# A change to a kernel

A Trainium2 kernel in raw Bass. Each change is traced through the code before it is run; then its result is given, and at the end why.

## The inputs

From the reference program:

~~~python
D_MODEL = 1024
BATCH = 1
SEQ = 512
DEPTH = 2
GRID_W = 64
CTX_LEN = 256
N_GROUPS = 4
HEADS = 4
HEAD_DIM = D_MODEL // (N_GROUPS * HEADS)
MIX_WIDTH = N_GROUPS * HEADS * HEAD_DIM
NA_WIN_R = 8
NA_WIN_C = 16
MLA_Q_LORA = 3 * D_MODEL // 16
MLA_KV_LORA = D_MODEL // 8
MLA_NOPE = HEAD_DIM
MLA_ROPE = HEAD_DIM // 2
MLA_V = HEAD_DIM
SWA_HKV = 2
SWA_GROUP = HEADS // SWA_HKV
SWA_WINDOW = 128
DIFF_DH = HEAD_DIM // 2
D_FF = 4 * D_MODEL
BLK = 128
ROPE_BASE = 10000.0
EPS = 1e-6
NEG_INF = -1e30
IN_SIZES = (
    HEADS * HEAD_DIM, HEADS * HEAD_DIM, HEADS * HEAD_DIM,
    MLA_Q_LORA, MLA_KV_LORA, MLA_ROPE,
    HEADS * HEAD_DIM, SWA_HKV * HEAD_DIM, SWA_HKV * HEAD_DIM,
    HEADS * 2 * DIFF_DH, HEADS * 2 * DIFF_DH, HEADS * HEAD_DIM,
)
IN_COLS = sum(IN_SIZES)
kernel_name = 'hybrid_parallel_heads_dit_block'
_drawn_inputs = setup_inputs
def setup_inputs(seed: int = 0) -> dict:
    key = jax.random.key(seed)
    ks = jax.random.split(key, 21)
    f32 = jnp.float32
    def nrm(k, shape, scale):
        return jax.random.normal(k, shape, f32) * scale
    def gain(k, shape):
        return 1.0 + 0.05 * jax.random.normal(k, shape, f32)
    return {
        'x': nrm(ks[0], (BATCH, SEQ, D_MODEL), 1.0),
        'c': nrm(ks[1], (BATCH, D_MODEL), 1.0),
        'ctx': nrm(ks[2], (BATCH, CTX_LEN, D_MODEL), 1.0),
        'c_ctx': nrm(ks[3], (D_MODEL,), 1.0),
        'w_ada': nrm(ks[4], (DEPTH, D_MODEL, 6 * D_MODEL), 0.5 * D_MODEL ** -0.5),
        'b_ada': nrm(ks[5], (DEPTH, 6 * D_MODEL), 0.02),
        'norm_attn_g': gain(ks[6], (DEPTH, D_MODEL)),
        'w_in': nrm(ks[7], (DEPTH, D_MODEL, IN_COLS), D_MODEL ** -0.5),
        'na_rpb': nrm(ks[8], (DEPTH, HEADS, 2 * NA_WIN_R - 1, 2 * NA_WIN_C - 1), 0.1),
        'mla_q_norm_g': gain(ks[9], (DEPTH, MLA_Q_LORA)),
        'mla_w_uq': nrm(ks[10], (DEPTH, MLA_Q_LORA, HEADS * (MLA_NOPE + MLA_ROPE)), MLA_Q_LORA ** -0.5),
        'mla_kv_norm_g': gain(ks[11], (DEPTH, MLA_KV_LORA)),
        'mla_w_ukv': nrm(ks[12], (DEPTH, MLA_KV_LORA, HEADS * (MLA_NOPE + MLA_V)), MLA_KV_LORA ** -0.5),
        'swa_sink': nrm(ks[13], (DEPTH, HEADS), 0.5),
        'diff_lambda': nrm(ks[14], (DEPTH, 4, DIFF_DH), 0.1),
        'diff_norm_g': gain(ks[15], (DEPTH, HEAD_DIM)),
        'w_out': nrm(ks[16], (DEPTH, MIX_WIDTH, D_MODEL), MIX_WIDTH ** -0.5),
        'norm_mlp_g': gain(ks[17], (DEPTH, D_MODEL)),
        'w_up': nrm(ks[18], (DEPTH, D_MODEL, D_FF), D_MODEL ** -0.5),
        'w_down': nrm(ks[19], (DEPTH, D_FF, D_MODEL), D_FF ** -0.5),
        'final_norm_g': gain(ks[20], (D_MODEL,)),
    }
def setup_inputs(seed=0):
    import zlib
    import numpy as np
    out = dict(_drawn_inputs(seed))
    spreads = {}
    factors = {'norm_attn_g': 7.021,
     'na_rpb': 8.0,
     'mla_q_norm_g': 8.0,
     'mla_w_uq': 2.81,
     'mla_kv_norm_g': 8.0,
     'swa_sink': 8.0,
     'diff_lambda': 3.496,
     'diff_norm_g': 7.517}
    for name, (base, spread) in spreads.items():
        noise = np.random.default_rng([zlib.crc32(name.encode()), seed]).standard_normal(out[name].shape)
        drawn = base * np.exp(spread * noise) if base else spread * noise
        out[name] = jnp.asarray(drawn.astype(out[name].dtype))
    for name, factor in factors.items():
        out[name] = (out[name] * factor).astype(out[name].dtype)
    return out
~~~

## The kernel

This version passes the check below. Parts that the changes do not touch are left out, as marked.

~~~python
from contextlib import ExitStack
import numpy as np
import concourse.bass as bass
from concourse import mybir
P = 128
D = 1024
KT = D // P
S, C = 512, 256
TOK = S + C
DEPTH = 2
HEADS, DH = 4, 64
GRID_W = 64
NA_COLS = 16
QLORA, KVLORA, ROPE = 192, 128, 32
NCHUNK = 32
NQ = 4
CPQ = NCHUNK // NQ
NADA = 6 * KT
ACOLS = 512
AHC = 6 * D // ACOLS
AKB = D // (2 * P)
EPS = 1e-6
NEG = -1e30
LOWEST = -3.0e38
ROPE_BASE = 10000.0
LAM_INIT = [0.8 - 0.6 * float(np.exp(-0.3 * l)) for l in range(DEPTH)]
GROUPS = "ACBD"
TILES = {
# ... lines 29 to 34 left out
NIN = 19
MIX0 = {"A": 0, "B": 2, "C": 4, "D": 6}
SCALE = {"A": DH ** -0.5, "B": (DH + ROPE) ** -0.5, "C": DH ** -0.5, "D": (DH // 2) ** -0.5}
V_BADA, V_GATTN, V_GMLP, V_GQ, V_GKV, V_DNG, V_SINK, V_LAM = 0, 48, 56, 64, 66, 67, 68, 72
V_LEN = 72 + 128
M_ID, M_ONES, M_BONES, M_P64, M_P32, M_REP, M_RROT = range(7)
RAW, WR, ZR, PR = 3, 3, 3, 4
LAG = 3
F32 = mybir.dt.float32
F32R = mybir.dt.float32r
ALU = mybir.AluOpType
ACT = mybir.ActivationFunctionType
AXX = mybir.AxisListType.X
def segs(width):
    return [(0, S)] + ([(S, C)] if width > S else [])
class Step:
    def __init__(self, kind=None, acc=None, b=None, br=None, c=None, col=None, comps=None, done=None, first=None,
                 g=None, gin=None, h=None, hb=None, hi=None, hs=None, i=None, j=None, job=None, jobs=None, kt=None,
                 l=None, last=None, lo=None, loc=None, m=None, mix=None, mul=None, n=None, pieces=None, qlo=None,
# ... lines 54 to 56 left out
        self.kind = kind
# ... lines 58 to 63 left out
        self.done = done
# ... lines 65 to 75 left out
        self.kt = kt
        self.l = l
        self.last = last
# ... lines 79 to 96 left out
        self.tr = tr
        self.tu = tu
# ... lines 99 to 104 left out
        self.which = which
# ... lines 106 to 111 left out
class Plan:
    def __init__(self):
        self.n = {}
        self.raw = []
        self.raw_free = []
        self.big_free = []
        self.t_free = []
        self.o_free = []
        self.z_free = [[] for _ in range(ZR)]
        self.nz = 0
        self.steps = []
        self.build()
    def tick(self, name):
        self.n[name] = self.n.get(name, 0) + 1
        return self.n[name]
    def add(self, kind, **kw):
        s = Step(kind=kind, **kw)
        self.steps.append(s)
        return s
    def big(self):
        self.big_free.append(None)
        return len(self.big_free) - 1, self.tick("big_ready")
    def tbank(self):
        self.t_free.append(None)
        return len(self.t_free) - 1, self.tick("t_ready")
    def wblock(self, name, l, idx):
        b = Step(i=self.tick("split_done"))
        b.source = (name, l, idx)
        return b
    def hilo(self):
        return self.tick("hi_done"), self.tick("lo_done")
    def ada(self, l, count, where, double=False):
        for _ in range(count):
            i = self.ada_next[l]
            if i >= AHC * AKB:
                return
            self.ada_next[l] += 1
            if not double:
                self.ada_sum()
            s = self.add("ada", l=l, i=i, j=i // AKB, kt=2 * (i % AKB))
            s.where, s.par = where, (s.j % 2 if double else 1)
            s.part = self.tick("ada_part")
            s.lo_before = self.n.get("lo_done", 0)
            if double:
                self.ada_sum()
            if i % AKB == AKB - 1:
                self.ada_pending = s
    def ada_sum(self):
        s, self.ada_pending = self.ada_pending, None
        if s is None:
            return
        tu, tr = self.tbank()
        done = self.tick("ada_done")
        self.t_free[tu] = ("ada_done", done)
        for t in range(ACOLS // P):
            self.ada_at[s.l, s.j * (ACOLS // P) + t] = done
        a = self.add("adasum", l=s.l, j=s.j, tu=tu, tr=tr, done=done)
        a.where, a.par, a.part = s.where, s.par, s.part
    def ssq(self, m, width):
        a = self.tick("sq_done")
        d = self.tick("acc_done") if m else None
        self.add("ssq", m=m, width=width, sq=a, acc=d).pool = False
    def stat(self, width):
        su, br = self.big()
        std = self.tick("std_done")
        self.big_free[su] = ("std_done", std)
        self.add("stat", width=width, su=su, br=br, std=std, acc=self.n["acc_done"])
        return std
    def norm(self, l, which, width, std):
        hs = []
        for _ in range(KT):
            if which == "final":
                hs.append(self.tick("y_done"))
            else:
                t = self.tick("t_done")
                hs.append((t, *self.hilo()))
        self.h_at = hs
        self.z_free = [[] for _ in range(ZR)]
        self.add("norm", l=l, which=which, width=width, std=std, hs=hs)
    def zslot(self):
        z = self.nz % ZR
        self.nz += 1
        w, self.z_free[z] = self.z_free[z], []
        return z, w
    def inproj(self, l, g, last):
        self.nz = 0
        self.gin += {"A": 0, "C": 2, "B": 3, "D": 0}[g]
# ... lines 199 to 255 left out
        self.t_free[s.krot[0]] = ("rope_done", s.krope)
# ... lines 257 to 275 left out
        self.t_free[s.qrot[0]] = ("rope_done", s.qmul)
# ... lines 277 to 355 left out
    def mlp(self, l):
        width = TOK if l < DEPTH - 1 else S
        for qd in range(NQ):
            us = []
            for c in range(CPQ):
# ... lines 361 to 367 left out
                hi, lo = self.hilo()
                us.append(lo)
                b.end = br
                self.add("up", l=l, b=b, c=c, su=su, br=br, relu=relu, u2=u2, hi=hi, lo=lo, width=width, hs=self.h_at)
            if qd == 0:
                self.ada_sum()
            for m in range(KT):
                if l + 1 < DEPTH:
                    self.ada(l + 1, 1, "gs")
                b = self.wblock("down", l, qd * KT + m)
                su, br = self.big()
                x = self.tick("x_done")
                self.big_free[su] = ("x_done", x)
                b.end = br
                self.add("down", l=l, b=b, m=m, su=su, br=br, x=x, us=us, width=width)
                if qd == NQ - 1:
                    self.ssq(m, width)
                    self.steps[-1].after = x
        self.ada_sum()
    def build(self):
        self.nu = 0
        self.gin = 0
        self.ada_next = [0] * DEPTH
        self.ada_at = {}
        self.ada_pending = None
        self.last_out = None
        for m in range(KT):
            self.ssq(m, TOK)
            self.steps[-1].after, self.steps[-1].pool = None, True
        std = self.stat(TOK)
        self.ada(0, 4 * AKB, "pb", double=True)
        self.ada_sum()
        for l in range(DEPTH):
            self.norm(l, "attn", TOK, std)
            st = None
            for g in GROUPS:
                self.inproj(l, g, st)
                st = self.attention(l, g)
            self.outproj(l, st)
            width = TOK if l < DEPTH - 1 else S
            self.norm(l, "mlp", width, self.stat(width))
            self.mlp(l)
            std = self.stat(width)
        self.norm(DEPTH - 1, "final", S, std)
        for s in self.steps:
            s.pair, s.paired = None, False
        for n, s in enumerate(self.steps):
            if s.kind == "norm" and s.which != "final":
                a, b = [u for u in self.steps[n + 1:] if u.kind in ("in", "up")][0:2]
                a.pair, b.paired = b, True
        blocks = [s.b for s in self.steps if s.kind in ("in", "out", "up", "down")]
        users = [s for s in self.steps if s.kind in ("in", "out", "up", "down")]
        for s in self.steps:
            s.ahead = []
        for i, s in enumerate(users):
            s.ahead = [] if i == 0 else blocks[i + 2:i + 3]
        first_norm = [s for s in self.steps if s.kind == "norm"][0]
        first_norm.ahead = blocks[0:3]
        for b in blocks:
            b.before = blocks[b.i - 1 - WR].end if b.i > WR else 0
        for s in self.steps:
            if s.kind == "ada":
                s.n = len(self.raw)
                self.raw.append(("ada", s.l, s.i))
                self.raw_free.append(("ada_part", s.part))
            for b in s.ahead:
                b.n = len(self.raw)
                self.raw.append(b.source)
                self.raw_free.append(("split_done", b.i))
            s.loads = len(self.raw)
    def outproj(self, l, st):
        g = st.g
        width = TOK if l < DEPTH - 1 else S
        for hb in range(2):
            b = self.wblock("out", l, MIX0[g] + hb)
            uses = []
            for mm in range(4):
                su, br = self.big()
                x = self.tick("x_done")
                self.big_free[su] = ("x_done", x)
                uses.append(Step(m=4 * hb + mm, su=su, br=br, x=x))
            b.end = uses[-1].br
            self.add("out", l=l, g=g, b=b, hb=hb, uses=uses, width=width, mix=st.mix[1])
            if g == GROUPS[-1]:
                for u in uses:
                    self.ssq(u.m, width)
                    self.steps[-1].after = u.x
            self.last_out = uses[-1].br
def build_program(nc, xt, cvec, vecs, gfin, mats, rope, maskna, masksw, rpb, wuq, wukv,
                  w_ada, w_in, w_out, w_up, w_down, out):
    plan = Plan()
    dram = {"ada": w_ada, "in": w_in, "out": w_out, "up": w_up, "down": w_down}
    steps = plan.steps
    with ExitStack() as ctx:
        def sb(name, shape, dt=F32):
            return ctx.enter_context(nc.sbuf_tensor(name, shape, dt))
# ... lines 464 to 466 left out
        pt = sb("pt", [P, 2, 6, 2 * P], F32R)
        raw = sb("raw", [P, RAW, D])
        w_hi, w_lo = sb("w_hi", [P, WR, D], F32R), sb("w_lo", [P, WR, D], F32R)
        z = sb("z", [P, ZR, TOK])
        gs = sb("gs", [P, 2048])
        pb = sb("pb", [P, PR, TOK])
        mix_hi, mix_lo = sb("mix_hi", [P, 2, TOK], F32R), sb("mix_lo", [P, 2, TOK], F32R)
        rt = sb("rt", [P, 2, S])
        mt = sb("mt", [P, 7, P])
        mna = sb("mna", [P, GRID_W])
        zeros = sb("zeros", [P, C])
        vec = sb("vec", [P, DEPTH, V_LEN])
        gf = sb("gf", [P, KT])
        cv, cs = sb("cv", [P, KT, 2]), sb("cs", [P, KT, 2])
        ada = sb("ada", [P, DEPTH, NADA, 2])
        amul = sb("amul", [P, KT, 2])
        otmp = sb("otmp", [DH, 2, 2 * P])
        col = sb("col", [P, 8, 8])
        eps = sb("eps", [P, 1])
        lam = sb("lam", [P, 8])
        nsink = sb("nsink", [P, HEADS])
        dgain = sb("dgain", [P, 1])
        MX, MX2, NM, L, ES, R, RL = range(7)
        big = [ctx.enter_context(nc.psum_tensor(f"big{i}", [P, 1024], F32)) for i in range(2)]
        tb = [ctx.enter_context(nc.psum_tensor(f"tb{i}", [P, 512], F32)) for i in range(2)]
        ob = [ctx.enter_context(nc.psum_tensor(f"ob{i}", [P, 512], F32)) for i in range(2)]
        def semaphore(name):
            return ctx.enter_context(nc.semaphore(name))
        acc_done = semaphore("acc_done")
        ada_done = semaphore("ada_done")
        ada_part = semaphore("ada_part")
        bias_done = semaphore("bias_done")
        big_ready = semaphore("big_ready")
        cexp_done = semaphore("cexp_done")
        cn_done = semaphore("cn_done")
        const_in = semaphore("const_in")
        diff_done = semaphore("diff_done")
        dve_step = semaphore("dve_step")
        exp_done = semaphore("exp_done")
        group_in = semaphore("group_in")
        half_done = semaphore("half_done")
        hi_done = semaphore("hi_done")
        hi_split = semaphore("hi_split")
        lam_dot = semaphore("lam_dot")
        lam_exp = semaphore("lam_exp")
        ln_done = semaphore("ln_done")
        lo_done = semaphore("lo_done")
        mix_done = semaphore("mix_done")
        mix_half = semaphore("mix_half")
        nmax_done = semaphore("nmax_done")
        o_ready = semaphore("o_ready")
        osum_done = semaphore("osum_done")
        pnorm_done = semaphore("pnorm_done")
        r_done = semaphore("r_done")
        relu_done = semaphore("relu_done")
        rope_done = semaphore("rope_done")
        silu_done = semaphore("silu_done")
        split_done = semaphore("split_done")
        sq_done = semaphore("sq_done")
        std_done = semaphore("std_done")
        t_done = semaphore("t_done")
        t_ready = semaphore("t_ready")
        u2_done = semaphore("u2_done")
        x_done = semaphore("x_done")
        x_in = semaphore("x_in")
        y_done = semaphore("y_done")
        z_done = semaphore("z_done")
        zeros_done = semaphore("zeros_done")
        raw_in = [semaphore(f"raw_in{i}") for i in range(RAW)]
        bias_in = [semaphore(f"bias_in{i}") for i in range(2)]
        out_done = [semaphore(f"out_done{i}") for i in range(PR)]
        sems = {"split_done": split_done, "t_ready": t_ready, "lo_done": lo_done, "z_done": z_done, "exp_done": exp_done,
                "bias_done": bias_done, "x_done": x_done, "relu_done": relu_done, "std_done": std_done,
                "rope_done": rope_done, "ada_done": ada_done, "ada_part": ada_part,
                "mix_done": mix_done}
        block = ctx.enter_context(nc.Block())
        def big_free(use):
            name, value = plan.big_free[use - 2]
            return sems[name], value
        def t_free(use):
            name, value = plan.t_free[use - 2]
            return sems[name], value
        def qk(slot, part):
            return arena[:, 2 * slot + part, :]
        vals = arena[:, 12:16, :].rearrange("p a b -> p (a b)").rearrange(
            "p (t h s d) -> p t h s d", t=6, h=HEADS, s=2)
        def ada_acc(s, v):
            k = 2 * s.par + v
            return pb[:, k, 0:ACOLS] if s.where == "pb" else gs[:, k * ACOLS:(k + 1) * ACOLS]
        def as32(ap):
            return ap.bitcast(F32)
        attns = [s for s in steps if s.kind == "attn"]
        group_no = {}
        for k, s in enumerate(attns):
            group_no[s.l, s.g] = k
        @block.sync
        def _(sp):
            for dst, src in ((vec[:, :, :], vecs), (gf[:, :], gfin), (cv[:, :, :], cvec),
                             (mt[:, :, :], mats), (mna[:, :], maskna)):
                sp.dma_start(dst, src).then_inc(const_in, 16)
            at = 0
            def blocks_until(n):
                nonlocal at
                while at < n:
                    name, l, idx = plan.raw[at]
                    if at >= RAW:
                        freed_by, value = plan.raw_free[at - RAW]
                        sp.wait_ge(sems[freed_by], value)
                    sp.dma_start(raw[:, at % RAW, :], dram[name][l, idx]).then_inc(raw_in[at % RAW], 16)
                    at += 1
            blocks_until(2)
            sp.dma_start(x[:, :, :], xt).then_inc(x_in, 16)
            for s in steps:
                blocks_until(s.loads)
                if s.kind == "in":
                    if s.first:
# ... lines 583 to 585 left out
                        if s.g == "A":
                            if s.l:
                                sp.wait_ge(ada_done, plan.ada_at[s.l, NADA - 1])
                            for h in range(2):
                                sp.dma_start(gs[:, h * 1024:(h + 1) * 1024], rpb[s.l, h]).then_inc(bias_in[h], 16)
# ... lines 591 to 597 left out
                if s.kind == "attn" and s.g == "A":
                    for h in range(2, HEADS):
                        sp.wait_ge(bias_done, max(u.bias[1] for u in s.units if u.h == h - 2 and u.biased))
                        sp.dma_start(gs[:, (h - 2) * 1024:(h - 1) * 1024], rpb[s.l, h]).then_inc(bias_in[h - 2], 16)
                if s.kind == "norm" and s.which == "final":
# ... lines 603 to 608 left out
        def _(pool):
            def split_lo(b):
                pool.wait_ge(hi_split, b.i)
                sl = (b.i - 1) % WR
                pool.tensor_tensor(w_lo[:, sl, :], raw[:, b.n % RAW, :], as32(w_hi[:, sl, :]), ALU.subtract).then_inc(split_done, 1)
            for s in steps:
                if s.kind == "ssq" and s.pool:
# ... lines 616 to 622 left out
                if s.kind == "attn" and s.g != "D":
# ... lines 624 to 626 left out
                    for t in range(2):
                        pool.wait_ge(osum_done, max(j.sum for j in s.jobs if j.h // 2 == t))
                        zz = z[:, t, 0:width]
                        pool.tensor_copy(mix_hi[:, t, 0:width], zz).then_inc(mix_half, 1)
# ... lines 631 to 633 left out
        def _(act):
            def hi_copy(dst, src, value):
                act.activation(dst, src, ACT.Copy).then_inc(hi_done, 1)
            def rope_hi(s_hi, s_sum, src, slot, width):
                act.wait_ge(rope_done, s_sum)
                hi_copy(qk(slot, 0)[:, 0:width], src, s_hi)
            def rsqrt(dst, tmp, total, n, value):
                act.activation(tmp, total, ACT.Ln, bias=eps[:, :], scale=1.0 / n).then_inc(ln_done, 1)
                act.wait_ge(ln_done, value)
                act.activation(dst, tmp, ACT.Exp, scale=-0.5).then_inc(std_done, 1)
            def split_hi(b):
                act.wait_ge(raw_in[b.n % RAW], 16 * (b.n // RAW + 1))
                if b.before:
                    act.wait_ge(big_ready, b.before)
                act.activation(w_hi[:, (b.i - 1) % WR, :], raw[:, b.n % RAW, :], ACT.Copy).then_inc(hi_split, 1)
            act.wait_ge(const_in, 16 * 5)
            act.activation(amul[:, :, :], cv[:, :, :], ACT.Exp, scale=-1.0).then_inc(cexp_done, 1)
            act.wait_ge(x_in, 16)
            act.wait_ge(zeros_done, 2)
            for s in steps:
# ... lines 654 to 684 left out
                elif s.kind == "vpost":
                    for p in s.pieces:
                        act.wait_ge(t_ready, p.tr)
                        src = tb[p.tu % 2][:, 0:p.n * P].rearrange("p (t h d) -> p t h d", t=p.n, h=2)
                        hi_copy(vals[:, p.kt:p.kt + p.n, 2 * s.slot:2 * s.slot + 2, 0, :], src, p.hi)
                elif s.kind == "rope":
                    rope_hi(s.hi, s.sum, z[:, s.z, 0:s.width], s.slot, s.width)
                elif s.kind == "bprep":
                    act.wait_ge(ada_done, s.ada_before)
                    act.wait_ge(z_done, s.zd)
                    act.activation(pb[:, 0, 0:s.wq], z[:, 0, 0:s.wq], ACT.Square).then_inc(sq_done, 1)
# ... lines 696 to 712 left out
                    for t, (u, hl) in enumerate(s.v):
                        act.wait_ge(t_ready, u[1])
                        hi_copy(vals[:, 2 * t:2 * t + 2, :, 0, :],
                                tb[u[0] % 2][:, :].rearrange("p (t h d) -> p t h d", t=2, h=HEADS), hl[0])
                elif s.kind == "attn":
                    sc = SCALE[s.g]
                    act.wait_ge(ada_done, s.ada_before)
                    if s.g == "D":
                        act.wait_ge(lam_dot, 2 * s.l + 2)
                        act.activation(lam[:, 2:4], lam[:, 0:2], ACT.Exp).then_inc(lam_exp, 1)
                    for i in range(len(s.units) + LAG + 1):
                        j = i - LAG - 1
                        if 0 <= j < len(s.units) and s.units[j].job.tiles[-1][0] == s.units[j].qt and s.units[j].last:
                            job = s.units[j].job
                            act.wait_ge(o_ready, job.ready)
                            if job.ou >= 2:
                                act.wait_ge(osum_done, plan.o_free[job.ou - 2])
                            act.activation(otmp[:, job.ou % 2, :], ob[job.ou % 2][DH:P, 0:2 * P], ACT.Copy).then_inc(half_done, 1)
                        j = i - LAG
                        if 0 <= j < len(s.units) and s.units[j].last:
# ... lines 733 to 737 left out
                            for p in u.pieces[:1]:
                                act.wait_ge(t_ready, p.tr)
                                hi_copy(pt[:, 0, p.kt:p.kt + p.n, qc:qc + P],
                                        tb[p.tu % 2][:, 0:p.n * P].rearrange("p (t q) -> p t q", t=p.n), p.hi)
                        if i < len(s.units):
# ... lines 743 to 746 left out
                            if i >= PR:
                                v = s.units[i - PR]
                                act.wait_ge(t_ready, (v if v.last else s.units[i - PR + 1]).pieces[-1].tr)
                            src = pr if u.biased else big[u.su % 2][:, S - u.wl:S + C]
                            ins = act.activation(pr, src, ACT.Exp, bias=c[:, NM:NM + 1], scale=sc, accum_out=c[:, L:L + 1])
# ... lines 752 to 756 left out
                        if 0 <= j < len(s.units) and s.units[j].last:
                            u = s.units[j]
                            qc = (u.qt % 2) * P
                            for p in u.pieces[1:]:
                                act.wait_ge(t_ready, p.tr)
                                hi_copy(pt[:, 0, p.kt:p.kt + p.n, qc:qc + P],
                                        tb[p.tu % 2][:, 0:p.n * P].rearrange("p (t q) -> p t q", t=p.n), p.hi)
                    if s.g == "D":
# ... lines 765 to 772 left out
                        for t, d in enumerate(s.dn):
                            act.wait_ge(cn_done, d.done)
                            act.activation(mix_hi[:, t, 0:width], z[:, t, 0:width], ACT.Copy).then_inc(mix_half, 1)
                elif s.kind == "up":
# ... lines 777 to 783 left out
        def _(dve):
            steps_done = [0]
            def link(ins):
                steps_done[0] += 1
                ins.then_inc(dve_step, 1)
                dve.wait_ge(dve_step, steps_done[0])
            def lo_sub(dst, src, hi, value, hi_value):
                dve.wait_ge(hi_done, hi_value)
                dve.tensor_tensor(dst, src, as32(hi), ALU.subtract).then_inc(lo_done, 1)
            def low(s, k):
                shift = 0 if s.which == "attn" else 3 * KT
                dve.wait_ge(hi_done, s.hs[k][1])
                for v, (c0, n) in enumerate(segs(s.width)):
                    ins = dve.scalar_tensor_tensor(out=h_lo[:, k, c0:c0 + n], in0=pb[:, k % PR, c0:c0 + n],
                                                   scalar=ada[:, s.l, shift + k, v:v + 1],
                                                   in1=as32(h_hi[:, k, c0:c0 + n]), op0=ALU.add, op1=ALU.subtract)
                ins.then_inc(lo_done, 1)
# ... lines 801 to 807 left out
            link(dve.reciprocal(amul[:, :, :], amul[:, :, :]))
            dve.tensor_tensor(cs[:, :, :], cv[:, :, :], amul[:, :, :], ALU.mult).then_inc(silu_done, 1)
            dve.wait_ge(silu_done, 1)
            n_bias = [0, 0]
            for s in steps:
                if s.kind == "ssq" and not s.pool:
                    dve.wait_ge(sq_done, s.sq)
                    if s.m:
                        if s.m > 1:
                            dve.wait_ge(acc_done, s.acc - 1)
                        dve.tensor_tensor(z[:, 2, 0:s.width], z[:, 2, 0:s.width], z[:, s.m % 2, 0:s.width], ALU.add).then_inc(acc_done, 1)
                elif s.kind == "ada":
                    dve.wait_ge(raw_in[s.n % RAW], 16 * (s.n // RAW + 1))
                    if s.kt:
                        dve.wait_ge(ada_part, s.part - 1)
                    elif s.lo_before:
                        dve.wait_ge(lo_done, s.lo_before)
                    for k in range(2):
                        for v in range(2):
                            acc, w, scalar = ada_acc(s, v), raw[:, s.n % RAW, k * ACOLS:(k + 1) * ACOLS], cs[:, s.kt + k, v:v + 1]
                            if s.kt + k == 0:
                                ins = dve.tensor_scalar(acc, w, scalar, None, ALU.mult)
                            else:
                                ins = dve.scalar_tensor_tensor(out=acc, in0=w, scalar=scalar, in1=acc, op0=ALU.mult, op1=ALU.add)
                        if k == 0:
                            link(ins)
                    ins.then_inc(ada_part, 1)
                elif s.kind == "adasum":
                    j0, n = s.j * (ACOLS // P), ACOLS // P
                    dve.wait_ge(t_ready, s.tr)
                    dve.tensor_tensor(ada[:, s.l, j0:j0 + n, :], tb[s.tu % 2][:, 0:2 * n].rearrange("p (m v) -> p m v", v=2),
                                      vec[:, s.l, V_BADA + j0:V_BADA + j0 + n].unsqueeze(2).broadcast_to([P, n, 2]),
                                      ALU.add).then_inc(ada_done, 1)
                elif s.kind == "norm":
                    dve.wait_ge(std_done, s.std)
                    if s.which != "final":
                        base = 0 if s.which == "attn" else 3 * KT
                        gcol = V_GATTN if s.which == "attn" else V_GMLP
                        dve.wait_ge(ada_done, plan.ada_at[s.l, base + 2 * KT - 1])
                        link(dve.scalar_tensor_tensor(out=amul[:, :, :], in0=ada[:, s.l, base + KT:base + 2 * KT, :], scalar=1.0,
                                                      in1=vec[:, s.l, gcol:gcol + KT].unsqueeze(2).broadcast_to([P, KT, 2]),
                                                      op0=ALU.add, op1=ALU.mult))
                    for k in range(KT):
                        if s.which == "final":
                            if k >= PR:
                                dve.wait_ge(out_done[k % PR], 16)
                            dve.scalar_tensor_tensor(out=pb[:, k % PR, 0:S], in0=x[:, k, 0:S], scalar=gf[:, k:k + 1],
                                                          in1=z[:, 1, 0:S], op0=ALU.mult, op1=ALU.mult).then_inc(y_done, 1)
                            continue
                        t, hi, lo = s.hs[k]
                        if k >= PR:
                            dve.wait_ge(lo_done, s.hs[k - PR][2])
                        for v, (c0, n) in enumerate(segs(s.width)):
                            ins = dve.scalar_tensor_tensor(out=pb[:, k % PR, c0:c0 + n], in0=x[:, k, c0:c0 + n],
                                                           scalar=amul[:, k, v:v + 1], in1=z[:, 1, c0:c0 + n],
                                                           op0=ALU.mult, op1=ALU.mult)
                        ins.then_inc(t_done, 1)
                        if k:
                            low(s, k - 1)
                    if s.which != "final":
                        low(s, KT - 1)
                elif s.kind == "in":
                    if s.what in ("q", "k"):
                        dve.wait_ge(big_ready, s.br)
                        lo_sub(qk(s.slot, 1)[:, 0:s.width], big[s.su % 2][:, 0:s.width], qk(s.slot, 0)[:, 0:s.width], s.lo, s.hi)
                elif s.kind == "vpost":
                    for p in s.pieces:
                        dve.wait_ge(t_ready, p.tr)
                        src = tb[p.tu % 2][:, 0:p.n * P].rearrange("p (t h d) -> p t h d", t=p.n, h=2)
                        v = vals[:, p.kt:p.kt + p.n, 2 * s.slot:2 * s.slot + 2]
                        lo_sub(v[:, :, :, 1, :], src, v[:, :, :, 0, :], p.lo, p.hi)
                elif s.kind == "rope":
# ... lines 880 to 884 left out
                    dve.tensor_tensor(dve_tmp[0], zt[:, 0:S], rt[:, 0, :], ALU.mult)
                    dve.wait_ge(t_ready, s.tr)
                    ins = dve.tensor_tensor(dve_tmp[1], tb[s.tu % 2][:, 0:S], rt[:, 1, :], ALU.mult)
                    ins.then_inc(rope_done, 1)
# ... lines 889 to 892 left out
                elif s.kind == "bprep":
# ... lines 894 to 903 left out
                    dve.wait_ge(big_ready, s.rep[1])
                    dve.wait_ge(t_ready, s.krot[1])
                    rep = big[s.rep[0] % 2]
                    dve.tensor_tensor(pb[:, 1, 0:S], rep[:, 0:S], rt[:, 0, :], ALU.mult)
# ... lines 908 to 918 left out
                    dve.wait_ge(z_done, s.qz)
                    dve.wait_ge(t_ready, s.qrot[1])
                    dve.tensor_tensor(pb[:, 0, 0:S], pb[:, 3, 0:S], rt[:, 0, :], ALU.mult)
                    dve.tensor_tensor(pb[:, 2, 0:S], tb[s.qrot[0] % 2][:, 0:S], rt[:, 1, :], ALU.mult).then_inc(rope_done, 1)
                    dve.wait_ge(rope_done, s.qmul)
                    dve.tensor_tensor(pb[:, 3, 0:S], pb[:, 0, 0:S], pb[:, 2, 0:S], ALU.add).then_inc(rope_done, 1)
                    dve.wait_ge(rope_done, s.qrope)
                    lo_sub(qk(2, 1)[:, 0:s.wq], pb[:, 3, 0:s.wq], qk(2, 0)[:, 0:s.wq], s.qhl[1], s.qhl[0])
                    for t, (u, hl) in enumerate(s.v):
                        dve.wait_ge(t_ready, u[1])
                        v = vals[:, 2 * t:2 * t + 2]
                        lo_sub(v[:, :, :, 1, :], tb[u[0] % 2][:, :].rearrange("p (t h d) -> p t h d", t=2, h=HEADS),
                               v[:, :, :, 0, :], hl[1], hl[0])
                elif s.kind == "attn":
# ... lines 933 to 944 left out
                    for i in range(len(s.units) + LAG + 1):
                        if i < len(s.units):
                            u = s.units[i]
                            c = col[:, u.un % 8, :]
                            if u.biased:
# ... lines 950 to 964 left out
                                if i >= PR:
                                    dve.wait_ge(t_ready, s.units[i - PR].pieces[-1].tr)
                                dve.wait_ge(big_ready, u.br)
                                pr = pb[:, u.un % PR, :]
# ... lines 969 to 972 left out
                                dve.tensor_tensor_reduce(pr[:, u.wl:u.w], sl[:, S:S + C], zeros[:, :], 1.0, c[:, MX2:MX2 + 1],
                                                              ALU.add, ALU.max, c[:, MX:MX + 1]).then_inc(bias_done, 1)
                                dve.wait_ge(bias_done, u.bias[1])
                            else:
# ... lines 977 to 993 left out
                        if 0 <= j < len(s.units) and s.units[j].last:
                            u = s.units[j]
                            qc = (u.qt % 2) * P
                            for p in u.pieces[:1]:
                                dve.wait_ge(t_ready, p.tr)
                                lo_sub(pt[:, 1, p.kt:p.kt + p.n, qc:qc + P],
                                       tb[p.tu % 2][:, 0:p.n * P].rearrange("p (t q) -> p t q", t=p.n),
# ... lines 1001 to 1019 left out
                        if 0 <= j < len(s.units) and s.units[j].last:
                            u = s.units[j]
                            qc = (u.qt % 2) * P
                            for p in u.pieces[1:]:
                                dve.wait_ge(t_ready, p.tr)
                                lo_sub(pt[:, 1, p.kt:p.kt + p.n, qc:qc + P],
                                       tb[p.tu % 2][:, 0:p.n * P].rearrange("p (t q) -> p t q", t=p.n),
# ... lines 1027 to 1038 left out
                elif s.kind in ("out", "down"):
                    uses = s.uses if s.kind == "out" else [s]
                    gate = 2 * KT if s.kind == "out" else 5 * KT
                    dve.wait_ge(ada_done, plan.ada_at[s.l, gate + KT - 1])
                    for u in uses:
                        dve.wait_ge(big_ready, u.br)
# ... lines 1045 to 1060 left out
        def _(pe):
            def mm(dst, lhs, rhs, start, stop):
                return pe.matmul(dst, lhs, rhs, start=start, stop=stop)
            def dense_pair(s, act_hi, act_lo):
# ... lines 1065 to 1077 left out
            def dense(dst, wsl, act_hi, act_lo, ks, wcols, width, need=None):
                n = len(ks)
                for i, k in enumerate(ks):
                    if need is not None:
                        pe.wait_ge(lo_done, need[i])
                    wc = wcols(k)
                    for p, (w, a) in enumerate(((w_hi, act_hi), (w_hi, act_lo), (w_lo, act_hi))):
                        for c0, m in segs(width):
                            ins = mm(dst[:, c0:c0 + m], w[:, wsl, wc:wc + P], a(k)[:, c0:c0 + m],
                                     i == 0 and p == 0, i == n - 1 and p == 2)
                return ins
            def plain(dst, terms, width):
                for c0, m in segs(width):
                    for i, (w, a) in enumerate(terms):
                        ins = mm(dst[:, c0:c0 + m], w, a[:, c0:c0 + m], i == 0, i == len(terms) - 1)
                return ins
            def mat(i):
                return mt[:, i, :]
            def b_prep(s):
# ... lines 1097 to 1111 left out
                if s.krot[0] >= 2:
                    pe.wait_ge(*t_free(s.krot[0]))
                plain(tb[s.krot[0] % 2], [(mat(M_RROT)[r], z[r, 1, :])], S).then_inc(t_ready, 1)
                pe.wait_ge(cn_done, s.cn[0])
                for t, u in enumerate([s.q[0][0], s.q[1][0], s.qr]):
# ... lines 1117 to 1126 left out
                if s.qrot[0] >= 2:
                    pe.wait_ge(*t_free(s.qrot[0]))
                plain(tb[s.qrot[0] % 2], [(mat(M_P32), pb[:, 3, :])], S).then_inc(t_ready, 1)
                for t, (u, _) in enumerate(s.v):
                    if u[0] >= 2:
                        pe.wait_ge(*t_free(u[0]))
                    for j in range(2):
                        c = (2 * t + j) * P
                        ins = mm(tb[u[0] % 2][:, j * 256:(j + 1) * 256], z[:, 2, c:c + P], ukv[:, 256:512], True, True)
                    ins.then_inc(t_ready, 1)
            def operands(g, h, t):
                if g == "A":
                    return [(h // 2, 2 + h // 2, slice(DH * (h % 2), DH * (h % 2) + DH))]
                if g == "C":
                    return [(h % 2, 2, slice(DH * (h // 2), DH * (h // 2) + DH))]
                if g == "B":
                    return [(h // 2, 3 + h // 2, slice(DH * (h % 2), DH * (h % 2) + DH)),
                            (2, 5, slice(ROPE * h, ROPE * h + ROPE))]
                c = 2 * h + t
                return [(c // 4, 2 + c // 4, slice(32 * (c % 4), 32 * (c % 4) + 32))]
            def transposes(u, pieces):
                if u.df:
                    pe.wait_ge(diff_done, u.df)
                else:
                    pe.wait_ge(pnorm_done, u.pn)
                for p in pieces:
                    if p.tu >= 2:
                        pe.wait_ge(*t_free(p.tu))
                    for n in range(p.n):
                        c = p.col + n * P
                        ins = pe.transpose(tb[p.tu % 2][:, n * P:(n + 1) * P], pb[:, u.un % PR, c:c + P], mat(M_ID))
                    ins.then_inc(t_ready, 1)
            def values(s, u):
                job = u.job
                pe.wait_ge(lo_done, u.pieces[-1].lo)
                if job.ou >= 2:
                    pe.wait_ge(osum_done, plan.o_free[job.ou - 2])
                hv = job.h // 2 if s.g == "C" else job.h
                kts = [4, 5] + sorted({k for _, loc in job.tiles for k in loc})
                for n, kt in enumerate(kts):
                    cols = [qt % 2 for qt, loc in job.tiles if kt >= 4 or kt in loc]
                    c = slice(cols[0] * P, (cols[-1] + 1) * P)
                    for part in range(2):
                        ins = mm(ob[job.ou % 2][:, c], vals[:, kt, hv, :, :].rearrange("p s d -> p (s d)"),
                                 pt[:, part, kt, c], n == 0 and part == 0, n == len(kts) - 1 and part == 1)
                ins.then_inc(o_ready, 1)
            def attn(s):
                pe.wait_ge(lo_done, s.qlo)
                for i in range(len(s.units) + LAG + 1):
                    if i < len(s.units):
# ... lines 1177 to 1181 left out
                        for a, b, k0 in parts:
                            ops = [(qk(qs, qp)[r, q], qk(ks, kp)[r, k0:k0 + b - a])
                                   for qs, ks, r in operands(s.g, u.h, u.t) for qp, kp in ((0, 0), (1, 0), (0, 1))]
                            for n, (w, m) in enumerate(ops):
                                ins = mm(big[u.su % 2][:, a:b], w, m, n == 0, n == len(ops) - 1)
                        ins.then_inc(big_ready, 1)
                    j = i - LAG
                    transposed = s.units[j] if 0 <= j < len(s.units) and s.units[j].last else None
                    if transposed:
                        transposes(transposed, transposed.pieces[:1])
                    j = i - LAG - 1
                    if 0 <= j < len(s.units) and s.units[j].job.tiles[-1][0] == s.units[j].qt and s.units[j].last:
                        values(s, s.units[j])
                    if transposed:
                        transposes(transposed, transposed.pieces[1:])
                if s.g == "D":
                    for t, d in enumerate(s.dn):
                        width = TOK if s.l < DEPTH - 1 else S
                        pe.wait_ge(sq_done, d.sq)
                        if d.su >= 2:
                            pe.wait_ge(*big_free(d.su))
                        plain(big[d.su % 2], [(mat(M_BONES), pb[:, t, :])], width).then_inc(big_ready, 1)
            pe.wait_ge(const_in, 16 * 5)
            for s in steps:
                if s.kind == "adasum":
                    pe.wait_ge(ada_part, s.part)
                    if s.tu >= 2:
                        pe.wait_ge(*t_free(s.tu))
                    for m in range(ACOLS // P):
                        for v in range(2):
                            ins = mm(tb[s.tu % 2][:, 2 * m + v:2 * m + v + 1], ada_acc(s, v)[:, m * P:(m + 1) * P],
                                     mat(M_ONES)[:, 0:1], True, True)
                    ins.then_inc(t_ready, 1)
                elif s.paired:
                    continue
                elif s.pair is not None:
                    dense_pair(s, h_hi, h_lo)
                elif s.kind == "stat":
                    pe.wait_ge(acc_done, s.acc)
                    if s.su >= 2:
                        pe.wait_ge(*big_free(s.su))
                    plain(big[s.su % 2], [(mat(M_ONES), z[:, 2, :])], s.width).then_inc(big_ready, 1)
                elif s.kind == "in":
                    pe.wait_ge(split_done, s.b.i)
                    if s.su >= 2:
                        pe.wait_ge(*big_free(s.su))
                    ins = dense(big[s.su % 2], (s.b.i - 1) % WR, lambda k: h_hi[:, k, :], lambda k: h_lo[:, k, :], range(KT),
                                lambda k: k * P, s.width, [hh[2] for hh in s.hs])
                    ins.then_inc(big_ready, 1)
                elif s.kind == "vpost":
                    pe.wait_ge(z_done, s.zd)
                    for p in s.pieces:
                        if p.tu >= 2:
                            pe.wait_ge(*t_free(p.tu))
                        for j in range(p.n):
                            kt = p.kt + j
                            ins = pe.transpose(tb[p.tu % 2][:, j * P:(j + 1) * P], z[:, s.z, kt * P:(kt + 1) * P], mat(M_ID))
                        ins.then_inc(t_ready, 1)
                elif s.kind == "rope":
                    pe.wait_ge(z_done, s.zd)
                    if s.tu >= 2:
                        pe.wait_ge(*t_free(s.tu))
                    plain(tb[s.tu % 2], [(mat(M_P64 if s.g == "C" else M_P32), z[:, s.z, :])], S).then_inc(t_ready, 1)
                elif s.kind == "bprep":
                    b_prep(s)
# ... lines 1247 to 1271 left out
def _matrices():
# ... lines 1273 to 1276 left out
    def rot(n):
        r = np.zeros((n, n), np.float32)
        for d in range(n // 2):
            r[d + n // 2, d] = -1.0
            r[d, d + n // 2] = 1.0
        return r
    m[:, M_P64] = np.kron(np.eye(2), rot(64))
    m[:, M_P32] = np.kron(np.eye(4), rot(32))
    m[DH:DH + ROPE, M_REP] = np.tile(np.eye(ROPE), (1, HEADS))
    m[DH:DH + ROPE, M_RROT] = np.tile(rot(ROPE), (1, HEADS))
    return m
def _rope_table(dim):
    nf = dim // 4
    freqs = (np.float32(ROPE_BASE) ** (-np.arange(nf, dtype=np.float32) / np.float32(nf))).astype(np.float32)
    t = np.arange(S)
    row, column = (t // GRID_W).astype(np.float32), (t % GRID_W).astype(np.float32)
    ang = np.concatenate([row[:, None] * freqs, column[:, None] * freqs], axis=1).astype(np.float32)
    f = np.arange(P) % (dim // 2)
    return np.stack([np.cos(ang)[:, f].T, np.sin(ang)[:, f].T], axis=1).astype(np.float32)
def _column_mask():
    qc = np.arange(P) % GRID_W
    c0 = np.clip(qc - NA_COLS // 2, 0, GRID_W - NA_COLS)[:, None]
    kc = np.arange(GRID_W)[None, :]
    return np.where((kc >= c0) & (kc < c0 + NA_COLS), 0.0, NEG).astype(np.float32)
def _window_mask():
    q, k = np.arange(P)[:, None], np.arange(P)[None, :]
    return np.concatenate([np.where(k >= q, 0.0, NEG), np.zeros((P, P)), np.where(k <= q, 0.0, NEG)], axis=1).astype(np.float32)
def _cols(v):
    return v.reshape(-1, P).T
# ... lines 1306 to 1318 left out
def _w_in_blocks(w):
    a, b, c, d = 0, 768, 1120, 1632
    order = list(range(a, a + 768))
    order += list(range(b, b + QLORA)) + list(range(b + 320, b + 352)) + [-1] * 32 + list(range(b + QLORA, b + 320))
    for h in (0, 2, 1, 3):
        order += list(range(c + DH * h, c + DH * (h + 1)))
    order += list(range(c + 256, c + 512)) + list(range(d, d + 768))
    padded = np.concatenate([w, np.zeros_like(w[:, :, :1])], axis=2)
    return np.ascontiguousarray(
        padded[:, :, order].reshape(DEPTH, KT, P, NIN, P).transpose(0, 3, 2, 1, 4)).reshape(DEPTH, NIN, P, D)
def _blocks(w, n):
    return np.ascontiguousarray(w.reshape(DEPTH, KT, P, n, P).transpose(0, 3, 2, 1, 4)).reshape(DEPTH, n, P, D)
def _rpb_windows(rpb):
    qc, kc = np.arange(GRID_W)[:, None], np.arange(GRID_W)[None, :]
    dc = np.clip(kc - qc + NA_COLS - 1, 0, 2 * NA_COLS - 2)
    win = rpb[:, :, :, dc].transpose(0, 1, 3, 2, 4)
    pad = np.zeros_like(win[:, :, :, :1])
    both = np.stack([np.concatenate([win, pad], axis=3), np.concatenate([pad, win], axis=3)], axis=2)
    return np.ascontiguousarray(both).reshape(DEPTH, HEADS, P, 1024)
def kernel(x, c, ctx, c_ctx, w_ada, b_ada, norm_attn_g, w_in, na_rpb, mla_q_norm_g, mla_w_uq, mla_kv_norm_g, mla_w_ukv,
# ... lines 1339 to 1374 left out
    args = {k: nc.dram_tensor(k + "_dram", v.shape, F32, kind="ExternalInput").ap() for k, v in arrays.items()}
    out = nc.dram_tensor("out_dram", (P, KT, S), F32, kind="ExternalOutput").ap()
# ... lines 1377 to 1381 left out
~~~

## The check

Each version is built for the chip and then run in the instruction-level simulator with its race detector on. The run must end, and the outputs must be finite and agree with the reference within bounds. A version can fail by a data race, a semaphore race, a deadlock, NaN or inf, wrong values, a read of memory that it has not written, or a refusal by the build. The simulator fills memory that was never written with NaN and refuses most reads of bytes that still belong to an earlier tile. The race detector takes semaphore waits and drains, with what follows from them, as order. Queue order serves between TensorE's matmuls and transposes, except in the row-tile case below; on another engine it does not order a compute instruction's write after an earlier compute instruction's read, whatever the distance. It also counts as data races, when nothing orders them, two engines on one PSUM bank and 32-partition quadrant, reads included; two matmuls from different row tiles of one tiling mode into one bank and quadrant; and two Pool instructions in which different Q7 cores both read or both write the same 16 partitions, the cores being counted from each operand's start partition. A wait on an engine's compute instruction covers its earlier compute instructions. Most reads of SBUF or PSUM bytes last written under another tensor's name are refused, padding included.

## Change 1, to the kernel above

~~~diff
--- before.py
+++ after.py
@@ -149,7 +149,7 @@
             if not double:
                 self.ada_sum()
             s = self.add("ada", l=l, i=i, j=i // AKB, kt=2 * (i % AKB))
-            s.where, s.par = where, (s.j % 2 if double else 1)
+            s.where, s.par = where, (s.j // 2 % 2 if double else 1)
             s.part = self.tick("ada_part")
             s.lo_before = self.n.get("lo_done", 0)
             if double:
@@ -395,7 +395,19 @@
             self.ssq(m, TOK)
             self.steps[-1].after, self.steps[-1].pool = None, True
         std = self.stat(TOK)
-        self.ada(0, 4 * AKB, "pb", double=True)
+        for pair in range(2):
+            for kb in range(AKB):
+                self.ada(0, 1, "pb", double=True)
+                if kb == 0:
+                    tu, tr = self.tbank()
+                s = self.add("adamm", l=0, j=2 * pair + 1, i=(2 * pair + 1) * AKB + kb, kt=2 * kb, tu=tu, tr=tr)
+                s.last = kb == AKB - 1
+                s.freed = ("t_ready", tr) if s.last else ("ada_mm", self.tick("ada_mm"))
+            s.done = self.tick("ada_done")
+            self.t_free[tu] = ("ada_done", s.done)
+            for t in range(ACOLS // P):
+                self.ada_at[0, s.j * (ACOLS // P) + t] = s.done
+            self.ada_next[0] += AKB
         self.ada_sum()
         for l in range(DEPTH):
             self.norm(l, "attn", TOK, std)
@@ -430,6 +442,10 @@
                 s.n = len(self.raw)
                 self.raw.append(("ada", s.l, s.i))
                 self.raw_free.append(("ada_part", s.part))
+            if s.kind == "adamm":
+                s.n = len(self.raw)
+                self.raw.append(("ada", s.l, s.i))
+                self.raw_free.append(s.freed)
             for b in s.ahead:
                 b.n = len(self.raw)
                 self.raw.append(b.source)
@@ -495,6 +511,7 @@
         acc_done = semaphore("acc_done")
         ada_done = semaphore("ada_done")
         ada_part = semaphore("ada_part")
+        ada_mm = semaphore("ada_mm")
         bias_done = semaphore("bias_done")
         big_ready = semaphore("big_ready")
         cexp_done = semaphore("cexp_done")
@@ -538,6 +555,7 @@
         sems = {"split_done": split_done, "t_ready": t_ready, "lo_done": lo_done, "z_done": z_done, "exp_done": exp_done,
                 "bias_done": bias_done, "x_done": x_done, "relu_done": relu_done, "std_done": std_done,
                 "rope_done": rope_done, "ada_done": ada_done, "ada_part": ada_part,
+                "ada_mm": ada_mm,
                 "mix_done": mix_done}
         block = ctx.enter_context(nc.Block())
         def big_free(use):
@@ -832,7 +850,7 @@
                         if k == 0:
                             link(ins)
                     ins.then_inc(ada_part, 1)
-                elif s.kind == "adasum":
+                elif s.kind == "adasum" or s.kind == "adamm" and s.last:
                     j0, n = s.j * (ACOLS // P), ACOLS // P
                     dve.wait_ge(t_ready, s.tr)
                     dve.tensor_tensor(ada[:, s.l, j0:j0 + n, :], tb[s.tu % 2][:, 0:2 * n].rearrange("p (m v) -> p m v", v=2),
@@ -843,7 +861,7 @@
                     if s.which != "final":
                         base = 0 if s.which == "attn" else 3 * KT
                         gcol = V_GATTN if s.which == "attn" else V_GMLP
-                        dve.wait_ge(ada_done, plan.ada_at[s.l, base + 2 * KT - 1])
+                        dve.wait_ge(ada_done, max(plan.ada_at[s.l, base + j] for j in range(2 * KT)))
                         link(dve.scalar_tensor_tensor(out=amul[:, :, :], in0=ada[:, s.l, base + KT:base + 2 * KT, :], scalar=1.0,
                                                       in1=vec[:, s.l, gcol:gcol + KT].unsqueeze(2).broadcast_to([P, KT, 2]),
                                                       op0=ALU.add, op1=ALU.mult))
@@ -1203,7 +1221,22 @@
                         plain(big[d.su % 2], [(mat(M_BONES), pb[:, t, :])], width).then_inc(big_ready, 1)
             pe.wait_ge(const_in, 16 * 5)
             for s in steps:
-                if s.kind == "adasum":
+                if s.kind == "adamm":
+                    pe.wait_ge(raw_in[s.n % RAW], 16 * (s.n // RAW + 1))
+                    if s.kt == 0:
+                        pe.wait_ge(silu_done, 1)
+                        if s.tu >= 2:
+                            pe.wait_ge(*t_free(s.tu))
+                    for k in range(2):
+                        for m in range(ACOLS // P):
+                            c = k * ACOLS + m * P
+                            ins = mm(tb[s.tu % 2][:, 2 * m:2 * m + 2], raw[:, s.n % RAW, c:c + P], cs[:, s.kt + k, :],
+                                     c == s.kt == 0, s.kt + k == KT - 1 and m == ACOLS // P - 1)
+                    if s.last:
+                        ins.then_inc(t_ready, 1)
+                    else:
+                        ins.then_inc(ada_mm, 1)
+                elif s.kind == "adasum":
                     pe.wait_ge(ada_part, s.part)
                     if s.tu >= 2:
                         pe.wait_ge(*t_free(s.tu))
~~~

### Trace

1. Hunks in order.
 - `ada`: `par` becomes `s.j // 2 % 2` when double, which picks rows of `pb`.
 - `build`: the 16 double ada steps become two pairs. In each pair, four "ada" steps (DVE) alternate with four new "adamm" steps (PE), with a `tbank`, `ada_mm` ticks and an `ada_done` tick.
 - Raw list: adamm blocks are appended with `s.freed`.
 - Semaphore `ada_mm` is created and entered in `sems`.
 - DVE: the adasum branch also serves the last adamm.
 - DVE norm: the wait becomes a max over `ada_at`.
 - PE: a new branch multiplies `raw` by `cs` into `tb`.

2. Plan by hand, with AHC = 12 and AKB = 4. Pair 0: `ada` takes i = 0,1,2,3 (j=0, parts 1..4). At kb=0 `tbank` gives tu=0, tr=1. adamm takes i = 4..7, j=1; `ada_mm` ticks 1,2,3, the last being freed by ("t_ready", 1). `done` = 1, `t_free[0]` = ("ada_done", 1), and `ada_next` becomes 8. Pair 1, kb=0: ada i=8, j=2, then `ada_sum` emits the pending j=0 with tu=1, tr=2, done=2. Only then does `tbank` give tu=2, tr=3. adamm i = 12..15, j=3, `ada_mm` 4,5,6, done=3, `ada_next` 16. The closing `ada_sum` for j=2 has tu=3, tr=4, done=4. Each of blocks 0..15 appears once, and later calls start at i=16 as before.

3. Do increments come in ticked order? PE meets adamm(j=1) last, adasum(j=0), adamm(j=3) last, adasum(j=2), giving `t_ready` 1,2,3,4. Each tr was taken before any later one is incremented. DVE meets the same four, giving `ada_done` 1,2,3,4. `ada_mm` comes from PE only. The local `tu` survives the inner `ada` call, so `t_free[2]` is the entry filled with ("ada_done", 3).

4. Raw ring, RAW=3. Even n is ada, odd n is adamm, n=0..15. Load n=3 waits `ada_part` 1; n=4 waits `ada_mm` 1; n=8 waits `raw_free[5]` = `ada_mm` 3; n=10 waits `raw_free[7]` = `t_ready` 1. After them come n=16 on `ada_mm` 6, n=17 on `ada_part` 8, n=18 on `t_ready` 3. The freeing increment sits on the last matmul of a block, and matmuls complete in program order according to the Trainium skill's TensorE page, so all eight reads are over. Readers wait `16 * (s.n // RAW + 1)`: n=1 slot 1 at 16, n=7 slot 1 at 48, n=15 slot 0 at 96. Only one DMA per slot is in flight, since a reload follows a consumer that waited for the whole earlier load.

5. Could this lock up? SP sends raw 0 and 1, then x, then goes by `s.loads`. PE first runs stat, which waits `acc_done`, fed from x and not from raw. DVE after ada i=3 waits `t_ready` 1, needing n=7, which needs `ada_part` 3 (n=4), already given. PE then runs adasum j=0 on `ada_part` 4, given. PE adamm j=3 waits `ada_done` 1, which DVE gives right after `t_ready` 1 and before ada i=8. Load n=10 waits `t_ready` 1, already due. DVE at adasum j=0 waits `t_ready` 2, which PE issues before adamm n=9. No cycle appears. At the end, n=18 waits for `t_ready` 3, which needs loads up to n=15 only.

6. PSUM arithmetic. Start is `c == s.kt == 0`, a chained test true only for c=0 and kt=0: the first matmul of the group. It clears the bits of bank `tb[0]` on all quadrants. For k=0, m=1..3, columns 2:4, 4:6, 6:8 find clear bits and overwrite; k=1 (c from 512) and later blocks add. The Trainium skill's PSUM page names this as a working idiom for groups on disjoint columns of one bank. Could another start hit that bank mid-group? The only PE step between adamm blocks that writes `tb` is adasum j=0, before the j=3 group and in bank 1. adasum j=2 comes after the j=3 group. Stop is set only on the last matmul, leaving columns 0:6 without their own stop; that page says `last_mm` has no observable effect, so the values stand, though whether a simulator asks more is not settled there.

7. Values and legality. `raw[:, slot, c:c+P]` is [128,128] as the stationary operand, `cs[:, kt+k, :]` is [128,2], output [128,2] in columns 2m, 2m+1. This sums over partitions of w times cs, the same sum as the DVE route followed by M_ONES. DVE reads `0:2*n` as (m v), matching. Operands are F32 in SBUF, output F32 in PSUM.

8. Who writes the operands before PE reads? `cs` comes from DVE with `silu_done` 1, and PE waits `silu_done` at kt=0; no printed line rewrites `cs`. `raw` is covered by `raw_in`. Does PE writing `tb[0]` collide with a reader? DVE reads group j=1 after `t_ready` 1, and PE's next write to bank 0 waits `ada_done` 1. Bank 1 reuse at tu=3 waits `t_free[1]` = `ada_done` 2. Use tu=4 waits `ada_done` 3. DVE reading bank 1 beside PE writing bank 0 touches different banks.

9. `pb` rows: j=0 gives par 0, rows 0 and 1; j=2 gives par 1, rows 2 and 3. With the old `j % 2`, j=2 would have returned to rows 0 and 1 while PE's adasum j=0 might be reading; the new formula removes that overlap. ada i=8 writes rows 2,3 first with `tensor_scalar`, so nothing unwritten is read. Its following accumulations wait `ada_part` and the inner `link`. The norm later rewrites `pb` rows after `ada_done` 4, which follows `t_ready` 4 and so both adasum reads.

10. Norm wait: `ada_at` for t 0..15 is 2,1,4,3 by fours. The former index 15 would give only 3, missing j=2 at 4; the max gives 4. MLP norms and other waits use j from 4 up, whose dones rise in order. For those with `ada_at[..., gate + KT - 1]`, gates 16 and 40 lie beyond the changed range. Total ada ticks up to here remain four, so recorded counts stay consistent.

11. Other engines: Pool ignores adamm in its printed branches, and DVE falls through for non-last adamm. `ahead`, `pair`, `paired`, `loads` are set on every step. The keywords given to `Step` (l, j, i, kt, tu, tr) are those already used by ada and adasum calls; part of `Step.__init__` is left out, as are some ACT branches.

12. Weighing: no printed line leaves an access unordered, and the counts meet. The riskiest new access is the shared-bank accumulation in `tb[0]`, closed by the single start at `c == s.kt == 0`, with the reuse of the bank closed by `pe.wait_ge(*t_free(s.tu))`. The remaining doubt is the lone stop flag. The forecast is a pass.

Verdict before the run: it passes the check (chance of passing: 91 in 100).

### Result

The version passed the check.

## Why change 1 passed

A near version failed with a data race:

~~~text
RaceCondition: Single-core race (core 0)
READ(ada) without proper synchronization with prior op WRITE(ada) which is DVE instruction #42, but this READ is only synchronized with DVE instructions through #41.
Prior Instruction I-4099 : DVE TensorTensor wait:S[t_ready]>=4 out=[dt.float32@ada_set+16:[[192, 128], [1, 8]]] in=[dt.float32@tb1_set:[[512, 128], [1, 8]], dt.float32@vec_set+8:[[400, 128], [1, 4], [0, 2]]] op=AluOpType.add  update:S[ada_done]++1
[cut]
~~~

From that version to this one:

~~~diff
--- before.py
+++ after.py
@@ -862,5 +862,5 @@
                         base = 0 if s.which == "attn" else 3 * KT
                         gcol = V_GATTN if s.which == "attn" else V_GMLP
-                        dve.wait_ge(ada_done, plan.ada_at[s.l, base + 2 * KT - 1])
+                        dve.wait_ge(ada_done, max(plan.ada_at[s.l, base + j] for j in range(2 * KT)))
                         link(dve.scalar_tensor_tensor(out=amul[:, :, :], in0=ada[:, s.l, base + KT:base + 2 * KT, :], scalar=1.0,
                                                       in1=vec[:, s.l, gcol:gcol + KT].unsqueeze(2).broadcast_to([P, KT, 2]),
~~~

The easiest place to break was the order of the sums. Pair 0 reserves `ada_done` 1 for j=1, then j=0 gets 2, j=3 gets 3 and j=2 gets 4. `ada_at` therefore no longer rises with the column. The first norm reads `ada` columns 0 to 15, and the old index `base + 2 * KT - 1` = 15 holds only 3. The `max(...)` gives 4.

The near version's message names that pair's write: `ada_set+16` is column 8, which is j=2, by the TensorTensor with `wait:S[t_ready]>=4`, DVE instruction #42. The read was ordered only through #41. The message does not print the reader; it is likely the norm's `amul` instruction. If so, both are on DVE, and by the message queue order does not serve. The Trainium skill's VectorE page says that the DRAIN after each op does not make a same-engine read after write safe, and that AWS's compiler likewise treats one as needing a semaphore.

In the passing kernel before the change, index 15 was summed last of the four, with value 4, so the old wait covered all.

The rest holds in the code. The only start in each PE group is `c == s.kt == 0`, bank reuse waits on `t_free`, and a raw slot that PE read is reloaded on `s.freed`.

The trace in hindsight. The forecast was right. Step 10 decided it: the old index gives 3, j=2 finishes at 4, and the maximum gives 4, which is what the near version's message shows. Step 2's ticks, step 4's ring waits (`ada_mm` 1, 3 and 6; `t_ready` 1 and 3) and step 9's rows all recount. One clause of step 10 is too wide: layer 1's attention norm also waits, and it reads j 0 to 3 of layer 1, not "j from 4 up". Those sums are still made in rising order, so the conclusion stands. Step 6 left open whether the simulator wants a stop for columns 0:6; the pass settles that for the simulator, not for the chip, where the skill page says `last_mm` has no observable effect. Step 11 rested partly on the left-out parts of `Step.__init__` and of the ACT branches.

To carry over. When a change reorders the instructions that fill parts of one buffer, recompute the semaphore value of every part a reader takes: a wait on the part with the highest index covers the others only while that part is finished last.
